# A change to a kernel

A Trainium2 kernel in raw Bass. Each change is traced through the code before it is run; then its result is given, and at the end why.

## The inputs

From the reference program:

~~~python
D_MODEL = 1024
BATCH = 1
SEQ = 512
DEPTH = 2
DEC_BATCH = 1
DEC_SEQ = 32
PAST_LEN = 512
CHUNK = 64
Q_BLOCK = 128
HEAD_DIM = 64
FOX_HEADS = 8
DIFF_HEADS = 4
RWKV_HEADS = 8
FOX_W = FOX_HEADS * HEAD_DIM
DIFF_W = DIFF_HEADS * 2 * HEAD_DIM
RWKV_W = RWKV_HEADS * HEAD_DIM
BRANCH_W = 512
N_BRANCH = 3
DECAY_LORA = 64
AAA_LORA = 64
GATE_LORA = 128
RWKV_IN = 3 * RWKV_W + DECAY_LORA + AAA_LORA + GATE_LORA
ROT_DIM = HEAD_DIM // 4
ROPE_THETA = 500000.0
N_MEM = 256
XATTN_HEADS = 4
XATTN_HEAD_DIM = 128
XATTN_W = XATTN_HEADS * XATTN_HEAD_DIM
FFN_HIDDEN = -(-8 * D_MODEL // (3 * 256)) * 256
IN_SPLITS = (FOX_W, FOX_W, FOX_W, FOX_HEADS, DIFF_W, DIFF_W, DIFF_W, RWKV_IN, N_BRANCH * D_MODEL)
IN_WIDTH = sum(IN_SPLITS)
RWKV_SPLITS = (RWKV_W, RWKV_W, RWKV_W, DECAY_LORA, AAA_LORA, GATE_LORA)
FORGET_BIAS_MEAN = 2.0
RMS_EPS = 1e-6
RWKV_GN_EPS = 64e-5
kernel_name = 'hybrid_fox_diff_rwkv7_stream_step'
~~~

The reference program's inputs, by name, type and shape:

~~~text
x_prompt: float32 [1, 512, 1024]
x_sample: float32 [1, 32, 1024]
mem_prompt: float32 [1, 256, 1024]
cache_fox_k: float32 [2, 1, 512, 8, 64]
cache_fox_v: float32 [2, 1, 512, 8, 64]
cache_fox_logf: float32 [2, 1, 512, 8]
cache_diff_k: float32 [2, 1, 512, 4, 2, 64]
cache_diff_v: float32 [2, 1, 512, 4, 128]
state_rwkv: float32 [2, 1, 8, 64, 64]
state_rwkv_shift: float32 [2, 1, 1792]
cache_mem_k: float32 [2, 1, 256, 4, 128]
cache_mem_v: float32 [2, 1, 256, 4, 128]
norm_mix_pre: float32 [2, 1024]
norm_mix_post: float32 [2, 1024]
w_in: float32 [2, 1024, 7944]
fox_forget_bias: float32 [2, 8]
diff_lambda: float32 [2, 4, 64]
diff_subln: float32 [2, 128]
rwkv_mu: float32 [2, 1792]
rwkv_w0: float32 [2, 512]
rwkv_w2: float32 [2, 64, 512]
rwkv_a0: float32 [2, 512]
rwkv_a2: float32 [2, 64, 512]
rwkv_g2: float32 [2, 128, 512]
rwkv_kk_scale: float32 [2, 512]
rwkv_ka: float32 [2, 512]
rwkv_rk: float32 [2, 8, 64]
rwkv_ln_gain: float32 [2, 512]
rwkv_ln_bias: float32 [2, 512]
w_branch: float32 [2, 3, 512, 1024]
w_out: float32 [2, 1024, 1024]
norm_x_pre: float32 [2, 1024]
norm_x_post: float32 [2, 1024]
norm_mem: float32 [2, 1024]
w_xq: float32 [2, 1024, 512]
w_xkv: float32 [2, 1024, 1024]
w_xo: float32 [2, 512, 1024]
norm_ffn_pre: float32 [2, 1024]
norm_ffn_post: float32 [2, 1024]
w_ffn_in: float32 [2, 1024, 5632]
w_ffn_out: float32 [2, 2816, 1024]
~~~

## The kernel

This version passes the check below. Parts that the changes do not touch are left out, as marked.

~~~python
from contextlib import ExitStack
import math
import numpy as np
import concourse.bass as bass
from concourse import mybir
F32 = mybir.dt.float32
BF16 = mybir.dt.bfloat16
F32R = mybir.dt.float32r
ACT = mybir.ActivationFunctionType
ALU = mybir.AluOpType
AX = mybir.AxisListType
ds = bass.ds
D_MODEL, SEQ, DEPTH, DEC_SEQ, PAST = 1024, 512, 2, 32, 512
# ... lines 14 to 19 left out
P = 128
T = SEQ + DEC_SEQ
HT = T // 2
KM = D_MODEL // P
TP = 9 * CHUNK
KF = FFN // P
# ... lines 26 to 60 left out
for _name, _w in (("ident", 128), ("stack", 192), ("bdones", 128), ("rot", 128), ("mfox", 128), ("mdiff", 128),
# ... lines 62 to 68 left out
for _name, _w in (("norm_mix_pre", 8), ("norm_mix_post", 8), ("norm_x_pre", 8), ("norm_x_post", 8), ("norm_mem", 8),
                  ("norm_ffn_pre", 8), ("norm_ffn_post", 8), ("rwkv_mu", 14), ("rwkv_w0", 4), ("rwkv_a0", 4),
                  ("rwkv_kk_scale", 4), ("rwkv_ka", 4), ("rwkv_rk", 4), ("rwkv_ln_gain", 4), ("rwkv_ln_bias", 4),
                  ("diff_subln", 1), ("state_rwkv_shift", 14)):
    _v[_name], NVEC_OF[_name] = _n, _w
# ... lines 74 to 79 stand in the diff
    c = np.zeros((P, NCONST), np.float32)
    def put(name, a):
        c[:, _c[name][0]:_c[name][1]] = a
    i64 = np.eye(64, dtype=np.float32)
    put("ident", np.eye(P))
    put("stack", np.tile(np.vstack([i64, i64]), (1, 3)))
    put("bdones", np.kron(np.eye(2), np.ones((64, 64))))
# ... lines 87 to 91 left out
    put("rot", rot)
    q, k = np.arange(P)[:, None], np.arange(P)[None, :]
    put("mfox", np.where(k <= q, 0.0, -1e30))
# ... lines 95 to 97 left out
    for name, m in (("up_d", -1.0 * ((r < s) & same)), ("up_s", r < s), ("up_i", r <= s),
                    ("lo_d", -1.0 * ((r > s) & same)), ("lo_o", (r > s) & ~same)):
        put(name, np.tile(np.vstack([m, m]), (1, 3)))
# ... lines 101 to 113 left out
def build_program(nc, A, C_const, C_rope, O):
# ... lines 115 to 119 left out
    with ExitStack() as ctx:
# ... lines 121 to 126 left out
        def sem(name):
            return ctx.enter_context(nc.semaphore(name))
# ... lines 129 to 133 left out
        brT, brTR = twins("brT", [P, 12, T])
# ... lines 135 to 148 left out
        PS = ctx.enter_context(nc.psum_tensor("PS", [P, 8, 512], F32))
# ... lines 150 to 153 left out
        def bank_on(b):
            return PS[:, b:min(b + 2, 8), :].rearrange("p a n -> p (a n)")
        def diff_scores(p, c):
            return pair(c) if DIFF_TILES[p] == 4 else PS[:, 2 * (p % 2) + c, :]
        def pair(q):
# ... lines 159 to 171 left out
        cv = carver(0)
# ... lines 173 to 175 left out
        cv = carver(FOX_BUF)
# ... lines 177 to 183 left out
        ONES = cv(SEQ)
        PAST_IN = FOX_BUF + 5 * T + 3 * (T + PAST) + 40 + 2 * T + SEQ
        HH = carver(NU - KM * T)(KM, T, of=UR)
        cv = carver(0)
        FQ, FK, FVR, FPK, FVT, FKT = ([], [], [], [], [], [])
        for _ in range(2):
            FQ.append(cv(2, T))
            FK.append(cv(2, T + PAST))
            FVR.append(cv(2, T))
            FPK.append(cv(2, 4, HEAD_DIM))
            FVT.append(cv(2, 9, HEAD_DIM))
# ... lines 195 to 201 stand in the diff
        DTMP, DST = cv(T), cv(3, 8)
        DQ, DK, DVR, DPK, DVT, DKT = ([], [], [], [], [], [])
        for h in range(2):
            if h == 1:
                cv = carver(FOX_BUF)
            DQ.append(cv(T))
            DK.append(cv(T + PAST))
            DVR.append(cv(T))
            DPK.append(cv(4, P))
            DVT.append(cv(9, P))
            DKT.append(cv(5, P))
        cv = carver(max(PAST_IN, 2 * FOX_BUF))
# ... lines 214 to 216 left out
        cv = carver(0)
# ... lines 218 to 221 left out
        LO = cv(12, T)
        cv = carver(0)
# ... lines 224 to 242 left out
        cv = carver(KM * T + T)
        YT, YL = cv(KM, T), carver(KM * T + T)(KM, T, of=UR)
# ... lines 245 to 251 left out
        cv = carver(KM * T + T)
# ... lines 253 to 258 left out
        XST = cv(3, 4)
        cv = carver(0)
# ... lines 261 to 264 left out
        cv = carver(KM * T + T)
        otok = cv(5, D_MODEL)
        ident_loaded, consts_loaded, x_loaded, x_put_act, setup_pe, consts_ready = (
            sem(n) for n in ("ident_loaded", "consts_loaded", "x_loaded", "x_put_act", "setup_pe", "consts_ready"))
        mem_loaded, mem_step, mem_turned, mem_ready = (sem("mem_" + n) for n in ("loaded", "step", "turned", "ready"))
        sq_added, far_half = sem("sq_added"), sem("far_half")
        slot_loaded = [sem(f"slot_loaded{i}") for i in range(RING)]
        split_done, part_used, x_split = sem("split_done"), sem("part_used"), sem("x_split")
        tile_done, tile_freed_act, tile_freed_dve = sem("tile_done"), sem("tile_freed_act"), sem("tile_freed_dve")
        bar = sem("phase_ended")
        vec_loaded, vec_turned, vec_ready = sem("vec_loaded"), sem("vec_turned"), sem("vec_ready")
        sq_act, sq_dve, sums_done, rstd_ready, h_ready = (
            sem(n) for n in ("sq_act", "sq_dve", "sums_done", "rstd_ready", "h_ready"))
        est_stored, est_free = [sem(f"est_stored{i}") for i in range(4)], sem("est_free")
        fx_free, df_free = ([sem(f"{n}_free{h}") for h in range(2)] for n in ("fx", "df"))
        rw_free = sem("rw_free")
        xs_free = sem("xs_free")
        rw_gate_loaded = sem("rw_gate_loaded")
        lf_step, lf_turned, lf_put, lf_stored, dc_ready = (
            sem(n) for n in ("lf_step", "lf_turned", "lf_put", "lf_stored", "dc_ready"))
# ... lines 285 to 292 stand in the diff
        (df_rot, df_rotated, df_scores, df_max, df_exp, df_comb, df_turned, df_put, df_out, df_sq, df_sum, df_rs,
         df_evac) = (sem("df_" + n) for n in ("rot", "rotated", "scores", "max", "exp", "comb", "turned", "put",
                                             "out", "sq", "sum", "rs", "evac"))
        lo_loaded, lo_mixed, lo_act, lo_done, lo_evac_act, lo_evac_dve, lo_stored = (
            sem("lo_" + n) for n in ("loaded", "mixed", "act", "done", "evac_act", "evac_dve", "stored"))
        (rw_loaded, rw_in, rw_sum, rw_clip, rw_exps, rw_chain, rw_state, rw_final, rw_fin, rw_stored) = (
            sem("rw_" + n) for n in ("loaded", "in", "sum", "clip", "exps", "chain", "state", "final", "fin",
                                     "stored"))
        rp_y, rp_mean, rp_yc, rp_sq, rp_var, rp_rs, rp_done = (
            sem("rp_" + n) for n in ("y", "mean", "yc", "sq", "var", "rs", "done"))
        rw_mm, rw_ev, rw_eva = ([sem(f"rw_{n}{g}") for g in range(3)] for n in ("mm", "ev", "eva"))
        xa_loaded, xa_stored, xa_scores, xa_max, xa_exp, xa_norm, xa_turned, xa_put, xa_out, xa_evac = (
            sem("xa_" + n) for n in ("loaded", "stored", "scores", "max", "exp", "norm", "turned", "put", "out",
                                     "evac"))
        end_turned, end_put, end_stored, end_put2 = (
            sem("end_" + n) for n in ("turned", "put", "stored", "put2"))
        fx_rows, shift_stored, lo_w_loaded = (
            sem(n) for n in ("fx_rows", "shift_stored", "lo_w_loaded"))
        lam_step, x_updated = sem("lam_step"), sem("x_updated")
        y_ready, g_ready = sem("y_ready"), sem("g_ready")
        gt_done, gt_evac, gt_cast, gt_free = sem("gt_done"), sem("gt_evac"), sem("gt_cast"), sem("gt_free")
        gt_stored = [sem("gt_stored0"), sem("gt_stored1")]
        gs_loaded, gs_ready, gs_free = [sem(f"gs_loaded{i}") for i in range(4)], sem("gs_ready"), sem("gs_free")
        late_done, late_evac, late_free = sem("late_done"), sem("late_evac"), sem("late_free")
        late_stored = [sem(f"late_stored{i}") for i in range(4)]
        settled = sem("settled")
        NBAR = 5
        def settle(eng):
            eng.sem_inc(settled, 1)
# ... lines 322 to 332 left out
        def _(sp):
            sp.dma_start(const("ident"), C_const[:, 0:P]).then_inc(ident_loaded, 16)
# ... lines 335 to 342 left out
            with sp.Fori(0, DEPTH) as l:
# ... lines 344 to 359 left out
                def branch_loads():
                    def fox_loads(it):
# ... lines 362 to 370 left out
                        for h in range(2):
# ... lines 372 to 382 left out
                            load(FVT[b][:, h, 5:9, :], hd("cache_fox_v")).then_inc(s, 16)
# ... lines 384 to 428 left out
                    for i in range(2):
                        r = R_RW + 1536 + P * i
                        load(LX[:, i, 1:SEQ + 1], proj_d[r:r + P, 0:SEQ]).then_inc(lo_loaded, 16)
# ... lines 432 to 442 left out
                    for p in range(RWKV_HEADS // 2):
                        sp.wait_ge(rw_free, l * 4 + p + 1)
                        for i in (1, 0, 2):
                            r = p * P + R_RW + 512 * i
                            load(W_RAW[:, i, 1:SEQ + 1], proj_d[r:r + P, 0:SEQ]).then_inc(rw_loaded, 16)
                            load(W_RAW[:, i, SEQ + 2:T + 2], proj_d[r:r + P, SEQ:T]).then_inc(rw_loaded, 16)
# ... lines 449 to 501 left out
            for b in range(5):
                sp.wait_ge(*((end_put, 5 + b // 2 + 1) if b % 2 == 0 else (end_put2, b // 2 + 1)))
                to = y_prompt[0, b * P:(b + 1) * P, 512:] if b < 4 else y_sample[0, :, 512:]
                sp.dma_start(to, otok[0:P if b < 4 else DEC_SEQ, b, 512:]).then_inc(far_half, 16)
            sp.wait_ge(far_half, 6 * 16)
        @block.tensor
        def _(pe):
            mm, tr = pe.matmul, pe.transpose
            ident = const("ident")
            pe.wait_ge(ident_loaded, 16)
            def setup():
                for a in range(KM):
# ... lines 514 to 521 left out
                    tr(PS[:, q + 1, 2 * P:2 * P + DEC_SEQ], xtok[0:DEC_SEQ, 4, a * P:(a + 1) * P],
                       ident[0:DEC_SEQ, 0:DEC_SEQ]).then_inc(setup_pe, 1)
# ... lines 524 to 558 left out
            def dense_split(l, g, q, v, rhs, first=True, last=True, it=0, per=0, per_v=None, need=None, exact=False,
                            rot=4, ready=None):
                pe.wait_ge(split_done, l * SPLITS + v + 2 + it * (per if per_v is None else per_v))
# ... lines 562 to 576 left out
                ins.then_inc(tile_done if last else part_used, 1)
# ... lines 578 to 594 left out
            with pe.Fori(0, DEPTH) as l:
# ... lines 596 to 598 left out
                tr(PS[:, 4, 0:NVEC], VR[0:NVEC, :], ident[0:NVEC, 0:NVEC]).then_inc(vec_turned, 1)
# ... lines 600 to 604 left out
                for v in range(2, N_IN):
# ... lines 606 to 612 left out
                    if v == FORGET_AT + 3:
# ... lines 614 to 617 left out
                        tr(PS[0:DEC_SEQ, 7, 32:40], AF[0:8, SEQ:T], ident[0:8, 0:8]).then_inc(lf_turned, 1)
                def late(s):
# ... lines 620 to 625 left out
                    for k in range(k0, k0 + 4):
                        xhi, xlo = of_h_split(k)
                        whi, wlo = (w[:, v % 2, k, :] for w in (WHI, WLO))
                        for i, (w, x) in enumerate(((whi, xhi), (whi, xlo), (wlo, xhi))):
                            ins = mm(PS[:, 7, 0:HT], w, half(x, h), start=(k == 0 and i == 0), stop=(k == 7 and i == 2))
# ... lines 631 to 633 left out
                late(0)
                pe.wait_ge(tile_freed_act, l * TILES + G_IN + N_IN + 4)
                pe.wait_ge(tile_freed_dve, l * TILES + G_IN + N_IN + 4)
# ... lines 637 to 662 stand in the diff
                    def fox_scores(k):
# ... lines 664 to 670 stand in the diff
                        if i < 4:
                            n = (i + 1) * P
                            q = FQ[it % 2][0:66, h, i * P:(i + 1) * P]
# ... lines 674 to 680 stand in the diff
                            ins = mm(PS[0:32, b + 1, 0:32], identb[0:32, 0:32], mfoxb[0:32, 0:32], start=False,
                                     stop=True)
# ... lines 683 to 690 stand in the diff
                        else:
                            for t in range(5):
                                w = P if t < 4 else DEC_SEQ
# ... lines 694 to 731 stand in the diff
                for it in range(DIFF_HEADS // 2):
                    g = pe.snap(l * 2 + it)
                    for h in range(2):
# ... lines 735 to 740 stand in the diff
                                pe.wait_ge(df_rs, g * 2 + h)
                                settle(pe)
                            if i == 1:
                                pe.wait_ge(df_evac, g * 2 + h + 1)
                                settle(pe)
                            for s in range(2):
                                ins = mm(PS[:, 2 * i + s, 0:HT], const("rot"), half(src, s), start=True,
                                         stop=True)
                            ins.then_inc(df_rot, 1)
                            if i == 0 and (it, h) != (0, 0):
# ... lines 751 to 757 stand in the diff
                        ins.then_inc(df_turned, 1)
                        for t in range(4):
                            ins = tr(PS[:, 5, t * P:(t + 1) * P], DPK[h][:, t, :], ident)
# ... lines 761 to 766 left out
                        for t in range(4):
                            ins = tr(PS[:, 4, t * P:(t + 1) * P], DK[h][:, t * P:(t + 1) * P], ident)
                        ins.then_inc(df_turned, 1)
                        pe.wait_ge(df_put, g * 18 + 9 * h + 2)
                        tr(PS[0:32, 5, 0:P], DVR[h][:, SEQ:T], ident)
                        tr(PS[0:32, 5, P:2 * P], DK[h][:, SEQ:T], ident).then_inc(df_turned, 1)
# ... lines 773 to 775 left out
                        def scores(p):
# ... lines 777 to 1115 left out
                for n in range(N_FFO):
                    k0 = 0
                    for part, kn in enumerate(FFO_SPLIT):
                        dense_split(l, G_FFO + n, n % 3, V_FFO + 3 * n + part,
                                    lambda k, k0=k0: (GH[:, k0 + k, :], GL[:, k0 + k, :]), first=(part == 0),
                                    last=(part == 2), rot=3, ready=(g_ready, l * KF + k0) if n == 0 else None)
# ... lines 1122 to 1124 left out
            for c in range(2):
                pe.wait_ge(x_updated, DEPTH * 24 + 4 * c + 4)
                for b in range(5):
# ... lines 1128 to 1131 left out
                    for a in range(4):
                        ins = tr(PS[0:w, j % 8, a * P:(a + 1) * P], xT[:, 4 * c + a, b * P:b * P + w], ident)
                    ins.then_inc(end_turned, 1)
        @block.scalar
        def _(act):
            def f(out, in_, func, **kw):
                return act.activation(out, in_, func, **kw)
            def copy(out, in_):
                return act.copy(out, in_)
            def exps_and_logs():
                act.preload_act_table_set("natural_log_exp_and_others")
            def sigmoids_and_tanhs():
                act.preload_act_table_set("sigmoid_and_others")
            exps_and_logs()
# ... lines 1146 to 1152 stand in the diff
            act.drain()
            def norm_square(l, k, a):
                act.wait_ge(x_updated, l * 24 + 4 * k + a + 1)
                f(SQ[:, a, :], xT[:, a, :], ACT.Square).then_inc(sq_act, 1)
            def norm_rstd(l, k):
                act.wait_ge(sums_done, l * 6 + k + 1)
                for h in range(2):
                    f(half(RS, h), PS[:, SUM_OF[k] + h, 0:HT], ACT.Ln, scale=1.0 / D_MODEL, bias=eps[:, 0:1])
                act.drain()
                f(RS, RS, ACT.Exp, scale=-0.5)
# ... lines 1163 to 1171 left out
            with act.Fori(0, DEPTH) as l:
# ... lines 1173 to 1183 left out
                for v, j in enumerate(IN_ORDER):
# ... lines 1185 to 1198 left out
                    if v == FORGET_AT + 4:
                        act.wait_ge(lf_turned, 2 * l + 2)
                        copy(LFT[:, 0:4, :].rearrange("p a b -> p (a b)"), PS[:, 7, 0:32])
                        copy(LFT[0:DEC_SEQ, 4, :], PS[0:DEC_SEQ, 7, 32:40])
                        act.drain().then_inc(lf_put, 1)
                def late_put(q):
                    act.wait_ge(late_free, l * 2 * N_LATE + q + 1)
                    act.wait_ge(late_done, l * 2 * N_LATE + q + 1)
# ... lines 1207 to 1236 stand in the diff
                            copy(FPT[:, k % 2, 0:P], b[:, 0:P])
                            copy(FPT[0:32, k % 2, P:P + 32], b[0:32, P:P + 32])
                            act.drain().then_inc(fx_put, 1)
                    for k in range(12):
                        if k == 0:
                            fox_prologue(0)
                        if k == 4:
                            fox_prologue(1)
                        if k < 10:
# ... lines 1246 to 1253 stand in the diff
                        act.wait_ge(df_turned, g * 18 + 9 * h + 1)
                        copy(DVT[h][:, 0:4, :].rearrange("p a b -> p (a b)"), PS[:, 4, :]).then_inc(df_put, 1)
# ... lines 1256 to 1266 left out
                        for k in range(7):
                            if k < 5:
                                i = DIFF_TILES[k]
                                m, n = (P, (i + 1) * P) if i < 4 else (DEC_SEQ, T)
                                for c in range(2):
                                    act.wait_ge(df_max, g * 20 + 10 * h + 2 * k + c + 1)
                                    f(DPB[0:m, k % 3, c, 0:n], diff_scores(k, c)[0:m, 0:n], ACT.Exp,
                                      bias=DST[0:m, k % 3, c:c + 1], accum_out=DST[0:m, k % 3, 2 + c:3 + c])
# ... lines 1275 to 1319 left out
                for p in range(4):
                    for i in range(3):
                        j = 3 * p + i
                        act.wait_ge(lo_done, l * 12 + j + 1)
                        for s in range(2):
                            src, to = PS[:, 2 * (j % 3) + s, 0:HT], half(LO[:, 4 * i + p, :], s)
# ... lines 1326 to 1339 left out
                for it in range(RWKV_HEADS // 4):
                    for p in range(2):
# ... lines 1342 to 1358 left out
                        def evac(s, gr):
# ... lines 1360 to 1376 left out
                        def skip(gr):
                            act.sem_inc(rw_eva[gr], 1)
# ... lines 1379 to 1406 left out
                act.sem_inc(tile_freed_act, N_BR)
# ... lines 1408 to 1412 left out
                for n in range(N_OUT):
                    put_squared(l, 1, G_OUT, n)
                    if n == 0:
                        act.wait_ge(mem_loaded, 16 * (l + 1))
                        for t in range(2):
                            f(brT[:, 2 * t, :], mtok[:, t, 0:T], ACT.Square, accum_out=small[:, 2 * t:2 * t + 1])
                            f(brT[:, 2 * t + 1, 0:D_MODEL - T], mtok[:, t, T:D_MODEL], ACT.Square,
                              accum_out=small[:, 2 * t + 1:2 * t + 2])
# ... lines 1421 to 1448 left out
                for k in range(22):
                    if k < 20:
                        m = P if k % 5 < 4 else DEC_SEQ
                        act.wait_ge(xa_max, l * 20 + k + 1)
                        f(XP[0:m, k % 3, :], PS[0:m, k % 3, 0:N_MEM], ACT.Exp, bias=XST[0:m, k % 3, 0:1],
                          accum_out=XST[0:m, k % 3, 1:2])
# ... lines 1455 to 1482 left out
            for c in range(2):
                for b in range(0, 5, c + 1):
                    w = P if b < 4 else DEC_SEQ
# ... lines 1486 to 1488 left out
        def _(dve):
            tt, ts, stt, copy = dve.tensor_tensor, dve.tensor_scalar, dve.scalar_tensor_tensor, dve.tensor_copy
# ... lines 1491 to 1493 left out
            dve.memset(eps[:, 2:3], 10.0 * math.log(2.0))
            dve.sem_inc(tile_freed_dve, 4)
# ... lines 1496 to 1502 stand in the diff
                copy(xT[:, a, 2 * P:T], PS[:, 3 + 2 * (a % 3), 0:T - 2 * P]).then_inc(x_updated, 1)
            dve.wait_ge(ident_loaded, 16)
            dve.wait_ge(consts_loaded, 16)
            copy(identb[:, :], const("ident"))
# ... lines 1507 to 1561 left out
            with dve.Fori(0, DEPTH) as l:
# ... lines 1563 to 1586 left out
                for v, j in enumerate(IN_ORDER):
                    tile(l, G_IN + v)
                    split_unit(l, v + 2)
                    if j is None:
# ... lines 1591 to 1593 left out
                        dve.sem_inc(tile_freed_dve, 1)
# ... lines 1595 to 1608 left out
                    if v == FORGET_AT + 3:
# ... lines 1610 to 1612 left out
                        dve.tensor_tensor_scan(DC[0:8, SEQ:T], ones_row[:, 0:DEC_SEQ], LFX[0:8, SEQ:T],
                                               DC[0:8, T + PAST - 1:T + PAST], ALU.mult, ALU.add)
                        dve.drain()
                        ts(NDC[0:8, :], DC[0:8, :], -1.0, None, ALU.mult)
                        dve.drain().then_inc(dc_ready, 1)
                def late_split(n):
                    dve.wait_ge(late_done, l * 2 * N_LATE + 2 * n + 2)
                    split_unit(l, V_LATE + n + 2)
                for it in range(FOX_HEADS // 2):
                    g = dve.snap(l * 4 + it)
                    def fox_max(k):
# ... lines 1624 to 1659 stand in the diff
                            dve.wait_ge(est_free, l * 12 + 16)
                            dve.wait_ge(lf_stored, (l + 1) * 64)
# ... lines 1662 to 1669 stand in the diff
                    g = dve.snap(l * 2 + it)
                    for h in range(2):
                        for i, x in enumerate((DQ[h], DK[h])):
# ... lines 1673 to 1679 left out
                            if i == 0:
                                ts(x, x, HEAD_DIM ** -0.5, None, ALU.mult)
                                dve.drain()
                            dve.sem_inc(df_rotated, 1)
# ... lines 1684 to 1756 left out
                for it in range(RWKV_HEADS // 4):
                    for p in range(2):
                        g = dve.snap((l * 2 + it) * 2 + p)
                        X = (Rx, Kx, Vx)
# ... lines 1761 to 1821 left out
                        for gr in range(3):
                            dve.sem_inc(rw_ev[gr], 1)
                        gate_rest(q0 + 3, it)
                        def evac(s, gr):
# ... lines 1826 to 1873 left out
                        for c in range(9):
                            dve.wait_ge(rw_state, g * 10 + c + 2)
                            to = c + 1 if c < 7 else c + 2
# ... lines 1877 to 1900 left out
                with dve.Fori(0, 2) as it:
                    for n in range(12):
                        i, to = n % 3, YT[:, ds(it * 4 + n // 3, 1), :]
# ... lines 1904 to 1920 left out
                dve.sem_inc(tile_freed_dve, N_OUT)
# ... lines 1922 to 1945 left out
                dve.sem_inc(tile_freed_dve, N_MEMKV)
# ... lines 1947 to 1951 left out
                def x_evac(h):
                    dve.wait_ge(xa_out, l * 4 + h + 1)
                    copy(OX[:, h, :], pair(3)[:, 0:T]).then_inc(xa_evac, 1)
# ... lines 1955 to 1971 left out
                dve.sem_inc(tile_freed_dve, N_XO)
# ... lines 1973 to 2005 left out
                dve.sem_inc(tile_freed_dve, N_FFO)
# ... lines 2007 to 2020 left out
        def _(pool):
            dma = pool.dma_start
            def wait(sem_, value):
                pool.wait_ge(sem_, value)
                settle(pool)
            for s_ in (*fx_free, *fx_free, *df_free, xs_free, gt_free, gt_free):
                pool.sem_inc(s_, 1)
            pool.sem_inc(late_free, 4)
            pool.sem_inc(est_free, 4)
            with pool.Fori(0, DEPTH) as l:
# ... lines 2031 to 2047 left out
                wait(vec_loaded, (l + 1) * 16 * 19)
                wait(plf_loaded, (l + 1) * 16)
                phase_end(pool, l, 0)
                def est_kept(e):
                    wait(est_stored[e % 4], 16 * (l * 3 + e // 4 + 1))
                    pool.sem_inc(est_free, 1)
                e = 0
                for v, j in enumerate(IN_ORDER):
                    if j is None:
                        continue
                    wait(tile_freed_act, l * TILES + G_IN + v + 5)
                    wait(tile_freed_dve, l * TILES + G_IN + v + 5)
# ... lines 2060 to 2063 left out
                    if v == FORGET_AT + 5:
                        wait(dc_ready, l + 1)
                        dma(dcum_d[0], DC[0:8, :]).then_inc(lf_stored, 16)
                        dma(dcum_d[1], NDC[0:8, :]).then_inc(lf_stored, 16)
                        wait(lf_put, l + 1)
                        dma(p_fox_logf[ds(l, 1)].rearrange("l b (t p) h -> p (l b t) h", p=P), LFT[:, 0:4, :]) \
                            .then_inc(lf_stored, 16)
                        dma(s_fox_logf[ds(l, 1)].rearrange("l b t h -> (l b t) h"), LFT[0:DEC_SEQ, 4, :]) \
# ... lines 2072 to 2074 left out
                def late_kept(q):
                    wait(late_stored[q % 4], 16 * (l * (N_LATE // 2) + q // 4 + 1))
                    pool.sem_inc(late_free, 1)
                def late_store(q):
                    wait(late_evac, l * 2 * N_LATE + q + 2)
                    r, h = (12 + q // 2) * P, q % 2
                    dma(proj_d[r:r + P, h * HT:(h + 1) * HT], ESTL[:, q % 4, :]).then_inc(late_stored[q % 4], 16)
                    if q >= 2:
                        late_kept(q - 2)
# ... lines 2084 to 2090 stand in the diff
                            dma(os_[ds(l, 1), :, :, it * 2 + h, :].rearrange("l b t d -> (l b t) d"),
                                t[it % 2][0:DEC_SEQ, h, 4, :]).then_inc(fx_stored[h], 16)
# ... lines 2093 to 2099 stand in the diff
                    g = pool.snap(l * 2 + it)
                    for h in range(2):
                        q0 = 24 + 7 * (2 * it + h)
                        late_store(q0)
                        wait(df_put, g * 18 + 9 * h + 4)
# ... lines 2105 to 2107 left out
                        dma(s_diff_v[ds(l, 1), :, :, ds(it * 2 + h, 1), :].rearrange("l b t h d -> (l b t h) d"),
                            DVT[h][0:DEC_SEQ, 4, :]).then_inc(df_stored[h], 16)
# ... lines 2110 to 2117 left out
                        wait(df_evac, g * 2 + h + 2)
                        wait(df_stored[h], (g + 1) * 64)
                        pool.sem_inc(df_free[h], 1)
# ... lines 2121 to 2127 left out
                def gate_kept(q, it=0):
                    wait(gt_stored[q % 2], 32 * (l * 12 + q // 2 + 1 + it * 4))
                    pool.sem_inc(gt_free, 1)
                def gate_store(q, it=0):
                    for h in range(2):
                        wait(gt_evac, l * 48 + 2 * q + h + 3 + it * 16)
# ... lines 2134 to 2139 left out
                wait(lo_evac_dve, l + 1)
# ... lines 2141 to 2143 left out
                wait(lo_stored, 16 * (l + 1))
                phase_end(pool, l, 2)
                for it in range(RWKV_HEADS // 4):
                    for p in range(2):
# ... lines 2148 to 2151 left out
                        wait(rw_fin, g + 1)
# ... lines 2153 to 2158 left out
                        wait(rw_stored, (g + 1) * 64)
                        pool.sem_inc(xs_free, 1)
                        wait(rp_done, g + 1)
                gate_kept(23)
                wait(shift_stored, (l + 1) * 32)
                phase_end(pool, l, 3)
                wait(gs_free, l * 24 + 28)
                dma(mtok[:, :, :], A["mem_prompt"].rearrange("b (t p) d -> p (b t) d", p=P)).then_inc(mem_loaded, 16)
                wait(sums_done, l * 6 + 2)
# ... lines 2168 to 2173 left out
                wait(xa_stored, (l + 1) * 32)
            for b in range(5):
                pool.wait_ge(end_put, b + 1)
                to = y_prompt[0, b * P:(b + 1) * P, 0:512] if b < 4 else y_sample[0, :, 0:512]
                dma(to, otok[0:P if b < 4 else DEC_SEQ, b, 0:512]).then_inc(end_stored, 16)
# ... lines 2179 to 2191 left out
def kernel(**inputs):
# ... lines 2193 to 2203 left out
    for name, a in zip(("const", "rope"), constants()):
        arrays[f"in_{name}_dram"] = a
        tables.append(nc.dram_tensor(f"in_{name}_dram", a.shape, _mybir.dt.from_np(a.dtype), kind="ExternalInput").ap())
# ... lines 2207 to 2211 left out
~~~

## The check

Each version is built for the chip and then run in the instruction-level simulator with its race detector on. The run must end, and the outputs must be finite and agree with the reference within bounds. A version can fail by a data race, a semaphore race, a deadlock, NaN or inf, wrong values, a read of memory that it has not written, or a refusal by the build. The simulator fills memory that was never written with NaN and refuses most reads of bytes that still belong to an earlier tile.

## Change 1, to the kernel above

~~~diff
--- before.py
+++ after.py
@@ -74,6 +74,25 @@
     _n += _w
 NVEC = _n
 FOX_TILES = tuple((0, i) for i in (0, 1, 4, 2, 3)) + tuple((1, i) for i in (0, 1, 2, 4, 3))
+FOX_PUTS, FOX_OUTS = 72, 40
+def fox_jobs():
+    order = []
+    for it in range(4):
+        for k in range(13):
+            if k in (0, 4):
+                order += [(it, x, k // 4) for x in "vkp"]
+            if k == 2 and it > 0:
+                order += [(it - 1, "f", n) for n in range(2)]
+            if 2 <= k <= 11:
+                order.append((it, "t", k - 2))
+            if k >= 3:
+                order.append((it, "o", k - 3))
+    order += [(3, "f", n) for n in range(2)]
+    return order
+FOX_ORDER = fox_jobs()
+FOX_BANK = {key: 4 + n % 3 for n, key in enumerate(FOX_ORDER)}
+FOX_COUNT = {key: 1 + sum((x[1] == "o") == (key[1] == "o") for x in FOX_ORDER[:n]) for n, key in enumerate(FOX_ORDER)}
+FOX_LAST = {key: FOX_ORDER[n - 3] if n >= 3 else None for n, key in enumerate(FOX_ORDER)}
 DIFF_TILES = (4, 0, 1, 2, 3)
 RW_LOADS = 10
 def constants():
@@ -195,7 +214,8 @@
             FKT.append(cv(2, 5, HEAD_DIM))
         cv = carver(max(PAST_IN, 2 * FOX_BUF))
         FP, FPT = cv(3, T), cv(2, 5 * P)
-        FST = cv(3, 4)
+        FST = cv(4, 4)
+        FO = cv(5, P)
         ESTL = carver(NU - KM * T - 4 * HT)(4, HT)
         cv = carver(0)
         ROPE = cv(2, T)
@@ -285,8 +305,8 @@
         plf_loaded = sem("plf_loaded")
         fx_loaded = [[sem(f"fx_loaded{b}{h}") for h in range(2)] for b in range(2)]
         fx_stored = [sem("fx_stored0"), sem("fx_stored1")]
-        fx_scaled, fx_scores, fx_max, fx_exp, fx_norm, fx_turned, fx_put, fx_out, fx_evac = (
-            sem("fx_" + n) for n in ("scaled", "scores", "max", "exp", "norm", "turned", "put", "out", "evac"))
+        fx_scaled, fx_scores, fx_max, fx_exp, fx_turned, fx_put, fx_out, fx_evac = (
+            sem("fx_" + n) for n in ("scaled", "scores", "max", "exp", "turned", "put", "out", "evac"))
         rope_loaded = sem("rope_loaded")
         df_loaded = [sem("df_loaded0"), sem("df_loaded1")]
         df_stored = [sem("df_stored0"), sem("df_stored1")]
@@ -637,26 +657,28 @@
                 settle(pe)
                 for it in range(FOX_HEADS // 2):
                     g = pe.snap(l * 4 + it)
-                    job = [0]
-                    def put_bank():
-                        j = job[0]
-                        job[0] += 1
-                        pe.wait_ge(fx_put, g * 16 + j + 1)
+                    def put_bank(key):
+                        last = FOX_LAST[key]
+                        if last is not None:
+                            if last[1] == "o":
+                                pe.wait_ge(fx_evac, l * FOX_OUTS + FOX_COUNT[last])
+                            else:
+                                pe.wait_ge(fx_put, l * FOX_PUTS + FOX_COUNT[last])
                         settle(pe)
-                        return PS[:, 4 + j % 2, :]
+                        return PS[:, FOX_BANK[key], :]
                     def fox_prologue(h):
                         pe.wait_ge(fx_loaded[it % 2][h], (l * 2 + it // 2 + 1) * 16 * 7)
-                        b = put_bank()
+                        b = put_bank((it, "v", h))
                         for t in range(5):
                             w = P if t < 4 else DEC_SEQ
                             ins = tr(b[0:w, t * 64:(t + 1) * 64], FVR[it % 2][0:64, h, t * P:t * P + w], ident[0:64, 0:64])
                         ins.then_inc(fx_turned, 1)
-                        b = put_bank()
+                        b = put_bank((it, "k", h))
                         for t in range(5):
                             w = P if t < 4 else DEC_SEQ
                             ins = tr(b[0:w, t * 64:(t + 1) * 64], FK[it % 2][0:64, h, t * P:t * P + w], ident[0:64, 0:64])
                         ins.then_inc(fx_turned, 1)
-                        b = put_bank()
+                        b = put_bank((it, "p", h))
                         for t in range(4):
                             ins = tr(b[0:64, t * P:(t + 1) * P], FPK[it % 2][:, h, t, :], ident)
                         ins.then_inc(fx_turned, 1)
@@ -664,7 +686,7 @@
                         h, i = FOX_TILES[k]
                         if i == 0:
                             pe.wait_ge(fx_scaled, g * 2 + h + 1)
-                            pe.wait_ge(fx_put, g * 16 + (3, 8)[h] + 2)
+                            pe.wait_ge(fx_put, l * FOX_PUTS + FOX_COUNT[(it, "p", h)])
                         if k >= 3:
                             pe.wait_ge(fx_exp, g * 10 + k - 2)
                         b = k % 3
@@ -674,7 +696,6 @@
                             mm(PS[:, b, 0:n], q, FK[it % 2][0:66, h, 0:n], start=True, stop=False)
                             ins = mm(PS[:, b, n - P:n], identb[:, :], mfoxb[:, :], start=False, stop=True)
                         else:
-                            pe.wait_ge(fx_evac, g * 2 + h + 2)
                             q = FQ[it % 2][0:66, h, SEQ:T]
                             mm(PS[0:32, b, :], q, FK[it % 2][0:66, h, T:T + PAST], start=True, stop=True)
                             mm(PS[0:32, b + 1, 0:32], q, FK[it % 2][0:66, h, SEQ:T], start=True, stop=False)
@@ -683,8 +704,9 @@
                         ins.then_inc(fx_scores, 1)
                     def fox_turn(k):
                         h, i = FOX_TILES[k]
-                        pe.wait_ge(fx_norm, g * 10 + k + 1)
-                        b = put_bank()
+                        pe.wait_ge(fx_exp, g * 10 + k + 1)
+                        settle(pe)
+                        b = put_bank((it, "t", k))
                         if i < 4:
                             for t in range(i + 1):
                                 ins = tr(b[:, t * P:(t + 1) * P], FP[:, k % 3, t * P:(t + 1) * P], ident)
@@ -694,38 +716,43 @@
                                 ins = tr(b[0:w, t * 32:(t + 1) * 32], FP[0:32, k % 3, t * P:t * P + w],
                                          ident[0:32, 0:32])
                         ins.then_inc(fx_turned, 1)
-                    jobs_of = []
                     def fox_values(k):
                         h, i = FOX_TILES[k]
-                        pe.wait_ge(fx_put, g * 16 + jobs_of[k] + 1 + 2)
-                        if i == 0:
-                            pe.wait_ge(fx_evac, g * 2 + h + 1)
-                        o = slice(64 * h, 64 * h + 64)
+                        pe.wait_ge(fx_put, l * FOX_PUTS + FOX_COUNT[(it, "t", k)])
+                        settle(pe)
+                        b = put_bank((it, "o", k))
                         if i < 4:
                             for t in range(i + 1):
-                                ins = mm(PS[o, 6, i * P:(i + 1) * P], FVT[it % 2][:, h, t, :],
-                                         FPT[:, k % 2, t * P:(t + 1) * P], start=(t == 0), stop=(t == i))
+                                ins = mm(b[:, 0:64], FPT[:, k % 2, t * P:(t + 1) * P], FVT[it % 2][:, h, t, :],
+                                         start=(t == 0), stop=(t == i))
                         else:
                             for t in range(4):
-                                mm(PS[o, 3, 64:96], FVT[it % 2][:, h, 5 + t, :], FPT[:, k % 2, t * 32:(t + 1) * 32],
+                                mm(b[0:32, 0:64], FPT[:, k % 2, t * 32:(t + 1) * 32], FVT[it % 2][:, h, 5 + t, :],
                                    start=(t == 0), stop=False)
-                            ins = mm(PS[o, 3, 64:96], FVT[it % 2][0:32, h, 4, :], FPT[0:32, k % 2, 128:160], start=False,
+                            ins = mm(b[0:32, 0:64], FPT[0:32, k % 2, 128:160], FVT[it % 2][0:32, h, 4, :], start=False,
                                      stop=True)
-                        if k % 5 == 4:
-                            ins.then_inc(fx_out, 1)
+                        ins.then_inc(fx_out, 1)
+                    def fox_final(pair):
+                        pe.wait_ge(fx_evac, l * FOX_OUTS + 10 * (pair + 1))
+                        settle(pe)
+                        b = put_bank((pair, "f", 0))
+                        for i in range(4):
+                            ins = tr(b[:, i * P:(i + 1) * P], FO[:, i, :], ident)
+                        ins.then_inc(fx_turned, 1)
+                        b = put_bank((pair, "f", 1))
+                        tr(b[:, 0:DEC_SEQ], FO[0:DEC_SEQ, 4, :], ident[0:DEC_SEQ, 0:DEC_SEQ]).then_inc(fx_turned, 1)
                     for k in range(13):
                         if k == 0:
                             fox_prologue(0)
                         if k == 4:
                             fox_prologue(1)
-                        if k < 10 and k != 8:
+                        if k < 10:
                             fox_scores(k)
                         if k < (12 if it else 11):
                             late(12 * it + k + (0 if it else 1))
-                        if k == 8:
-                            fox_scores(k)
+                        if k == 2 and it > 0:
+                            fox_final(it - 1)
                         if 2 <= k <= 11:
-                            jobs_of.append(job[0])
                             fox_turn(k - 2)
                         if k >= 3:
                             fox_values(k - 3)
@@ -735,6 +762,7 @@
                         s0 = 4 * 12 + 14 * (2 * it + h)
                         if (it, h) == (0, 0):
                             late(s0)
+                            fox_final(3)
                         pe.wait_ge(df_loaded[h], (g + 1) * 16 * 5)
                         for i, src in enumerate((DQ[h], DK[h])):
                             if i == 0 and (it, h) != (0, 0):
@@ -751,7 +779,7 @@
                                 late(s0)
                             if i == 0 and (it, h) == (0, 0):
                                 late(s0 + 1)
-                                pe.wait_ge(fx_evac, l * 8 + 10)
+                                pe.wait_ge(fx_put, (l + 1) * FOX_PUTS)
                                 settle(pe)
                         for t in range(4):
                             ins = tr(PS[:, 4, t * P:(t + 1) * P], DVR[h][:, t * P:(t + 1) * P], ident)
@@ -1146,7 +1174,6 @@
             act.sem_inc(tile_freed_act, 4)
             act.sem_inc(gt_evac, 2)
             act.sem_inc(late_evac, 1)
-            act.sem_inc(fx_put, 2)
             for a in range(KM):
                 act.wait_ge(setup_pe, a + 1)
                 copy(xT[:, a, 0:2 * P], PS[:, 2 + 2 * (a % 3), 0:2 * P]).then_inc(x_put_act, 1)
@@ -1207,30 +1234,32 @@
                     copy(ESTL[:, q % 4, :], PS[:, 7, 0:HT]).then_inc(late_evac, 1)
                 for it in range(FOX_HEADS // 2):
                     g = act.snap(l * 4 + it)
-                    job = [0]
-                    def next_job():
-                        j = job[0]
-                        job[0] += 1
-                        act.wait_ge(fx_turned, g * 16 + j + 1)
-                        return PS[:, 4 + j % 2, :]
+                    def next_job(key):
+                        act.wait_ge(fx_turned, l * FOX_PUTS + FOX_COUNT[key])
+                        return PS[:, FOX_BANK[key], :]
                     def fox_prologue(h):
-                        for to in (FVT, FKT):
-                            b = next_job()
+                        for to, x in ((FVT, "v"), (FKT, "k")):
+                            b = next_job((it, x, h))
                             copy(to[it % 2][:, h, 0:4, :].rearrange("p a b -> p (a b)"), b[:, 0:256])
                             copy(to[it % 2][0:DEC_SEQ, h, 4, :], b[0:DEC_SEQ, 256:320])
                             act.drain().then_inc(fx_put, 1)
-                        b = next_job()
+                        b = next_job((it, "p", h))
                         copy(FK[it % 2][0:64, h, T:T + PAST], b[0:64, :]).then_inc(fx_put, 1)
+                    def fox_final(pair):
+                        b = next_job((pair, "f", 0))
+                        copy(brT[:, pair, 0:SEQ], b).then_inc(fx_put, 1)
+                        b = next_job((pair, "f", 1))
+                        copy(brT[:, pair, SEQ:T], b[:, 0:DEC_SEQ]).then_inc(fx_put, 1)
                     def fox_exp(k):
                         i = FOX_TILES[k][1]
                         act.wait_ge(fx_max, g * 10 + k + 1)
                         m, n = (P, (i + 1) * P) if i < 4 else (DEC_SEQ, T)
-                        f(FP[0:m, k % 3, 0:n], bank_on(k % 3)[0:m, 0:n], ACT.Exp, bias=FST[0:m, k % 3, 0:1],
-                          accum_out=FST[0:m, k % 3, 1:2])
+                        f(FP[0:m, k % 3, 0:n], bank_on(k % 3)[0:m, 0:n], ACT.Exp, bias=FST[0:m, k % 4, 0:1],
+                          accum_out=FST[0:m, k % 4, 1:2])
                         act.drain().then_inc(fx_exp, 1)
                     def fox_put(k):
                         i = FOX_TILES[k][1]
-                        b = next_job()
+                        b = next_job((it, "t", k))
                         if i < 4:
                             copy(FPT[:, k % 2, 0:(i + 1) * P], b[:, 0:(i + 1) * P]).then_inc(fx_put, 1)
                         else:
@@ -1246,8 +1275,12 @@
                             fox_exp(k)
                         if k % 2 == (1 if it else 0):
                             late_put(6 * it + k // 2)
+                        if k == 2 and it > 0:
+                            fox_final(it - 1)
                         if k >= 2:
                             fox_put(k - 2)
+                    if it == 3:
+                        fox_final(3)
                 for it in range(DIFF_HEADS // 2):
                     g = act.snap(l * 2 + it)
                     for h in range(2):
@@ -1496,7 +1529,6 @@
             for s_ in (split_done, rw_free):
                 dve.sem_inc(s_, 1)
             dve.sem_inc(gs_free, 4)
-            dve.sem_inc(fx_evac, 2)
             dve.sem_inc(df_evac, 1)
             for a in range(KM):
                 dve.wait_ge(setup_pe, a + 1)
@@ -1624,36 +1656,35 @@
                         h, i = FOX_TILES[k]
                         m, n = (P, (i + 1) * P) if i < 4 else (DEC_SEQ, T)
                         dve.wait_ge(fx_scores, g * 10 + k + 1)
-                        dve.tensor_reduce(FST[0:m, k % 3, 0:1], bank_on(k % 3)[0:m, 0:n], AX.X, ALU.max,
+                        dve.tensor_reduce(FST[0:m, k % 4, 0:1], bank_on(k % 3)[0:m, 0:n], AX.X, ALU.max,
                                           negate=True).then_inc(fx_max, 1)
-                    def fox_norm(k):
-                        h, i = FOX_TILES[k]
-                        m, n = (P, (i + 1) * P) if i < 4 else (DEC_SEQ, T)
+                    def fox_inverse(k):
+                        m = P if FOX_TILES[k][1] < 4 else DEC_SEQ
                         dve.wait_ge(fx_exp, g * 10 + k + 1)
-                        dve.reciprocal(FST[0:m, k % 3, 2:3], FST[0:m, k % 3, 1:2])
+                        dve.reciprocal(FST[0:m, k % 4, 2:3], FST[0:m, k % 4, 1:2])
                         dve.drain()
-                        ts(FP[0:m, k % 3, 0:n], FP[0:m, k % 3, 0:n], FST[0:m, k % 3, 2:3], None, ALU.mult) \
-                            .then_inc(fx_norm, 1)
                     def fox_scale(h):
                         dve.wait_ge(fx_loaded[it % 2][h], (l * 2 + it // 2 + 1) * 16 * 7)
                         ts(FQ[it % 2][0:64, h, :], FQ[it % 2][0:64, h, :], HEAD_DIM ** -0.5, None, ALU.mult).then_inc(fx_scaled, 1)
-                    def fox_evac(h):
-                        dve.wait_ge(fx_out, g * 2 + h + 1)
-                        r = slice(64 * h, 64 * h + 64)
-                        copy(brT[r, it, 0:SEQ], PS[r, 6, :])
-                        copy(brT[r, it, SEQ:T], PS[r, 3, 64:96])
-                        dve.drain().then_inc(fx_evac, 1)
-                    for k in range(11):
+                    def fox_evac(k):
+                        h, i = FOX_TILES[k]
+                        m = P if i < 4 else DEC_SEQ
+                        dve.wait_ge(fx_out, g * 10 + k + 1)
+                        ts(FO[0:m, i, 64 * h:64 * h + 64], PS[0:m, FOX_BANK[(it, "o", k)], 0:64], FST[0:m, k % 4, 2:3], None,
+                           ALU.mult).then_inc(fx_evac, 1)
+                    for k in range(14):
                         if k == 0:
                             fox_scale(0)
                         if k == 4:
                             fox_scale(1)
-                        if k == 8:
-                            fox_evac(0)
+                        if k >= 4:
+                            fox_evac(k - 4)
                         if k < 10:
                             fox_max(k)
-                        if k >= 1:
-                            fox_norm(k - 1)
+                        if 1 <= k <= 10:
+                            fox_inverse(k - 1)
+                        if k == 12:
+                            late_split(3 * it + 2)
                         if k in (3, 8):
                             late_split(3 * it + k // 8)
                         if (it, k) == (0, 3):
@@ -1662,8 +1693,6 @@
                             dve.memset(FQ[1][64:66, :, :], 1.0)
                             dve.memset(FK[1][64:66, :, :], 1.0)
                             dve.drain().then_inc(fx_rows, 1)
-                    late_split(3 * it + 2)
-                    fox_evac(1)
                 dve.wait_ge(rope_loaded, 16 * (l + 1))
                 settle(dve)
                 for it in range(DIFF_HEADS // 2):
@@ -2084,7 +2113,7 @@
                 for it in range(FOX_HEADS // 2):
                     g = pool.snap(l * 4 + it)
                     for h in range(2):
-                        wait(fx_put, g * 16 + (3, 8)[h] + 2)
+                        wait(fx_put, l * FOX_PUTS + FOX_COUNT[(it, "p", h)])
                         for t, op, os_ in ((FVT, p_fox_v, s_fox_v), (FKT, p_fox_k, s_fox_k)):
                             dma(op[ds(l, 1), :, :, it * 2 + h, :].rearrange("l b (t p) d -> p (l b t) d", p=P),
                                 t[it % 2][:, h, 0:4, :]).then_inc(fx_stored[h], 16)
@@ -2093,7 +2122,7 @@
                         for q in ((0, 1), (2, 3, 4, 5))[h]:
                             late_store(6 * it + q)
                     for h in range(2):
-                        wait(fx_evac, g * 2 + h + 3)
+                        wait(fx_evac, l * FOX_OUTS + 10 * it + 5 * (h + 1))
                         wait(fx_stored[h], (g + 1) * 64)
                         pool.sem_inc(fx_free[h], 1)
                 for it in range(DIFF_HEADS // 2):
~~~

### Trace

1. Hunks in order.
- Top: adds `FOX_ORDER`, `FOX_BANK`, `FOX_COUNT` and `FOX_LAST`.
- Buffers: `FST` grows from 3 to 4 slots, `FO = cv(5, P)` is new.
- Semaphores: `fx_norm` goes.
- PE: `put_bank(key)` rotates banks 4, 5, 6. `fox_scores` loses its `fx_evac` wait. `fox_turn` waits `fx_exp`. `fox_values` swaps operands and writes `b[:, 0:64]`. `fox_final` is new. The diff branch gets `fox_final(3)` and a wait for `(l+1)*72`.
- ACT: loses the initial `fx_put` 2, uses keyed jobs, and writes `brT`.
- DVE: loses the initial `fx_evac` 2. `fox_inverse` replaces `fox_norm`, there is an evacuation per tile, and the loop runs to 14.
- Pool: new wait counts.

2. Counts. Per `it` there are 6 prologue, 10 "t" and 10 "o" jobs, and 8 "f" jobs in all. Non-"o" makes 64 + 8 = 72 and "o" makes 40, matching `FOX_PUTS, FOX_OUTS = 72, 40`. The v and k puts increment once each after a drain; p, t, f0 and f1 once each. The counts need no initial increment, so both removals are consistent.

3. Does each engine follow `FOX_ORDER`?
- PE trip 0: v, k, p. Trip 2: f0, f1 (if `it > 0`), then t0. Trip 3: t1, o0. Trip 4: v, k, p, t2, o1. Trip 12: o9. This equals the list.
- ACT: prologue at 0 and 4, `fox_final` at k == 2 before `fox_put(0)`, and `fox_final(3)` after the last loop. The order of non-"o" jobs is the same.
- DVE evacuates 0..9 in order.

4. Bank reuse. In the steady state t(n) has o(n-3) three jobs back, and o(n-1) has t(n-1). `put_bank` waits `fx_evac` or `fx_put` accordingly. The trip 4 p job has o0 three back and waits for evacuation 10·it+1. Each bank thus has one user at a time. Job 0 of a layer has `None`; before it PE waits for both `tile_freed` semaphores at `+ N_IN + 4`, which covers the projection's banks.

5. Was the removed `fx_evac` wait guarding anything still present? It guarded columns 64:96 of bank 3, where the old output lay. Bank 3 now takes only the second half of an i = 4 score (k = 2 or 8, b = 2). For k = 2 of the next `it` no `fx_exp` wait is issued in `fox_scores`, but PE already passed `fox_turn(9)`, which waited `fx_exp, g*10 + 10` of the pair before. Banks 0 to 3 are read out by then.

6. FP and FPT rings. `fox_exp(k)` overwrites `FP[k % 3]`, last read by `fox_turn(k-3)` in trip k-1. It follows `fx_max(k)`, hence `fx_scores(k)`, issued in trip k. The Trainium skill's TensorE page states that matmuls start and complete in program order. `FPT[k % 2]` is rewritten only after t(k) in trip k+2, while values(k-2) ran in trip k+1.

7. `FST` ring of 4. DVE trip k does `fox_evac(k-4)`, `fox_max(k)`, `fox_inverse(k-1)`. At k = 4: evac(0) reads slot 0 column 2, max(4) writes slot 0 column 0, inverse(3) writes slot 3. Inverse(4) writes slot 0 column 2 in trip 5, after evac(0) and a drain. Exp(4) writes slot 0 column 1; inverse(0) read that in trip 1 and drained before max(4). Across `it`, evac(9) uses slot 1 in trip 13 and inverse(1) follows in trip 2. The reciprocal is drained before its scalar use. Three slots would have collided, four do not.

8. Is `FO` safe with one copy? `fox_final(it-1)` reads it in PE trip 2. The first new write is evac(0), which needs `fx_out` of o0 in trip 3. O0's bank predecessor is f1, so PE waits `fx_put` of f1 first. Reads wait for `fx_evac` 10·(pair+1). All 128 columns for tiles 0 to 3, and 32 rows of tile 4, are written by both heads. For pair 3, diff writes over that region come after diff scores, issued after `fox_final(3)`.

9. Values. The stationary `FPT` [keys, 128 queries] against moving `FVT` [keys, 64] gives [query, d]. For i = 4, `FPT[:, t*32:(t+1)*32]` pairs with `FVT` 5+t, and `128:160` with slot 4 on 32 rows. Scaling by 1/sum per query row is right, since rows are now queries. Transposing `FO` puts column 64h+d on partition 64h+d, the old `brT` layout. Operands are legal: DVE and ACT read PSUM and write SBUF, and a 512-column fp32 transpose output fills one bank.

10. Deadlock. DVE trip 4 needs out(0) from PE trip 3, which needs exps 0 to 2 plus scores(3). PE's p in trip 4 needs evac(0), which DVE reaches after max(3) and inverse(2), both fed by PE trips up to 3. At the end, DVE trip 12 does evac(8) (PE trip 11), then `late_split(3*it+2)`, whose late work is s = 12·it+11, issued in PE trip 11 (it 0: trip 10). Evac(9) needs PE trip 12. The next pair's p waits evac(9), already free to run. PE trip 2 `fox_final` waits 10·it, met in DVE trip 13. ACT reaches its `fox_final` after exp(2), whose scores precede the transposes on PE. No cycle appears.

11. Scores(8) moved ahead of the late piece waits only `fx_exp` for exp(5). The late piece 12·it+8 is unit 3·it+2, needing `late_split(3*it)` from DVE trip 3. That holds.

12. Pool. `10 * it + 5 * (h + 1)` gives 5 and 10 evacuations. FOX_TILES 0 to 4 are head 0, so its buffers are finished. `late_free`: after `late_store` 6·it-1 it stands at 6·it+2, enough for the late puts in ACT trips 1 and 3.

13. Into diff: `fx_evac` 40 was waited in `fox_final(3)` and `fx_put` (l+1)·72 before bank 4 is written, so banks 4 to 6 are free. `brT` is written by ACT; its readers are in left-out lines, and phase ends stand between.

14. Space. Growth is 4 + 640 elements, 2576 bytes as fp32. `FP, FPT, FST, FO` total 1632 + 1280 + 16 + 640 = 3568 elements below `ESTL`. `NU` is left out, so the room cannot be formed. `DPB`, indexed 3 × 2 × up to T, needs 3264 elements in the arena; its declaration is hidden.

15. Weighing. The riskiest new access is the single `FO`, rewritten by evac(0) while the previous pair's transposes read it; `fx_out` of o0, after `put_bank`'s wait for f1, closes it. What remains is hidden lines: arena size and the late protocol. The forecast is a pass.

Verdict before the run: it passes the check (chance of passing: 86 in 100).

### Result

The version passed the check. It also gave the right result on a Trainium2 chip.

## Why change 1 passed

A near version deadlocked:

~~~text
DeadlockException: Deadlock detected!
simulate(): machine quiescent with 9 timeline(s) still parked — deadlock:
  Core 0: PE waits for DVE, DVE waits for PE.
  The program has branches, so an instruction said to be still to come may never run.
  Core 0: PE is stuck at I-2990 (EventSemaphore, just before kernel.py:683): fx_evac (Sem162) is 0 and must be >= 1. DVE I-17624 (TensorScalarPtr, kernel.py:1673) would add 1, but comes 1 instruction after I-17622, where DVE is stuck; 39 more instructions would add to it.
[cut]
~~~

From that version to this one:

~~~diff
--- before.py
+++ after.py
@@ -665,5 +665,5 @@
                             else:
                                 pe.wait_ge(fx_put, l * FOX_PUTS + FOX_COUNT[last])
-                            settle(pe)
+                        settle(pe)
                         return PS[:, FOX_BANK[key], :]
                     def fox_prologue(h):
@@ -1678,8 +1678,8 @@
                         if k == 4:
                             fox_scale(1)
+                        if k >= 4:
+                            fox_evac(k - 4)
                         if k < 10:
                             fox_max(k)
-                        if k >= 4:
-                            fox_evac(k - 4)
                         if 1 <= k <= 10:
                             fox_inverse(k - 1)
~~~

The tightest place is trip 4 of the first pair. In `FOX_ORDER`, o0 is entry 5 and the head 1 prologue is entries 6, 7 and 8, so `FOX_LAST` of `(0, "p", 1)` is `(0, "o", 0)` and `put_bank` waits for `fx_evac` >= 1. PE calls `fox_prologue(1)` before `fox_scores(4)`. DVE must therefore evacuate tile 0 without waiting for scores 4. The passing loop does so: `if k >= 4: fox_evac(k - 4)` stands before `fox_max(k)`.

The near version had those two calls the other way round. `fox_max(4)` waited for `fx_scores` = 5, which PE gives only after the prologue, while the prologue waited for the evacuation behind that max. The message fits: `fx_evac` is 0 and must be >= 1, DVE's `TensorScalarPtr` I-17624 would add 1, and 39 more follow, 40 in all, as `FOX_OUTS` says. That I-17622 is the `fox_max(4)` step is likely; its kind and semaphore are not printed. The moved `settle(pe)` takes no part in this cycle.

The rule comes from the code and the message: a release must not stand, on its own engine, behind a wait that the released engine meets only later.

The trace in hindsight. Step 10 decided it: "PE's p in trip 4 needs evac(0), which DVE reaches after max(3) and inverse(2)" is the protection that the near version lacked; step 7 had recorded the DVE order.

Step 11, "The late piece 12·it+8", fails for pair 0, where trip 8 issues piece 9; both belong to unit 3·it+2, so its conclusion stands.

Steps 4, 13 and 14 leaned partly on left-out lines: projection banks, readers of `brT`, and `NU`. The pass settles that the arena had room and that the late protocol does not hang in the simulator; the chip run gave the right result separately.

To carry over. When a change makes producer and evacuator share rotating PSUM banks, find each job's bank predecessor and check that the evacuating engine reaches that release before any wait on work the producer issues after the job.
